# A change to a kernel

A Trainium2 kernel in Tile for eight cores. Each change is traced through the code before it is run; then its result is given, and at the end why.

## The inputs

From the reference program:

~~~python
D_MODEL = 2048
BATCH = 1
SEQ = 128
DEPTH = 1
DEC_BATCH = 1
DEC_SEQ = 512
PAST_LEN = 256
GRID_W = 64
HEAD_DIM = 128
ATTN_WIDTH = D_MODEL // 2
NA_HEADS = ATTN_WIDTH // HEAD_DIM
POOL_WIDTH = D_MODEL - ATTN_WIDTH
POOL_GROUPS = 4
POOL_GROUP_WIDTH = POOL_WIDTH // POOL_GROUPS
POOL_WINDOWS = (2, 4, 8, 16)
MIX_WIDTH = ATTN_WIDTH + POOL_WIDTH
IN_WIDTH = 3 * ATTN_WIDTH + POOL_WIDTH
WIN_R_MAX = 8
WIN_C = 16
STRIP_C = 2 * WIN_C
Q_BLOCK = 128
D_FF = ((8 * D_MODEL + 3 * 256 - 1) // (3 * 256)) * 256
EPS = 1e-6
NEG = -1e30
kernel_name = "hybrid_natten_poolmix_flow_step"
_drawn_inputs = setup_float32
def setup_float32(seed: int = 0) -> dict:
    key = jax.random.key(0)
    ks = jax.random.split(key, 24)
    f32 = jnp.float32
    def nrm(k, shape, scale):
        return jax.random.normal(k, shape, f32) * scale
    def gain(k, shape):
        return 1.0 + 0.05 * jax.random.normal(k, shape, f32)
    return {
        "x_prompt": nrm(ks[0], (BATCH, SEQ, D_MODEL), 1.0),
        "x_sample": nrm(ks[1], (DEC_BATCH, DEC_SEQ, D_MODEL), 1.0),
        "cache_k": nrm(ks[2], (DEC_BATCH, DEPTH, PAST_LEN, NA_HEADS, HEAD_DIM), 1.0),
        "cache_v": nrm(ks[3], (DEC_BATCH, DEPTH, PAST_LEN, NA_HEADS, HEAD_DIM), 1.0),
        "c": nrm(ks[4], (DEC_BATCH, D_MODEL), 1.0),
        "c_ctx": nrm(ks[5], (D_MODEL,), 1.0),
        "w_ada": nrm(ks[6], (DEPTH, D_MODEL, 6 * D_MODEL), 0.5 * D_MODEL ** -0.5),
        "b_ada": nrm(ks[7], (DEPTH, 6 * D_MODEL), 0.02),
        "norm1_g": gain(ks[8], (DEPTH, D_MODEL)),
        "w_in": nrm(ks[9], (DEPTH, D_MODEL, IN_WIDTH), D_MODEL ** -0.5),
        "q_norm_g": gain(ks[10], (DEPTH, HEAD_DIM)),
        "k_norm_g": gain(ks[11], (DEPTH, HEAD_DIM)),
        "rpb": nrm(ks[12], (DEPTH, NA_HEADS, 2 * WIN_R_MAX - 1, 2 * WIN_C - 1), 0.1),
        "w_pool": nrm(ks[13], (DEPTH, POOL_GROUPS, POOL_GROUP_WIDTH, POOL_GROUP_WIDTH), POOL_GROUP_WIDTH ** -0.5),
        "pool_scale": gain(ks[14], (DEPTH, POOL_WIDTH)),
        "out_norm_attn_g": gain(ks[15], (DEPTH, ATTN_WIDTH)),
        "out_norm_pool_g": gain(ks[16], (DEPTH, POOL_WIDTH)),
        "w_out": nrm(ks[17], (DEPTH, MIX_WIDTH, D_MODEL), MIX_WIDTH ** -0.5),
        "norm2_g": gain(ks[18], (DEPTH, D_MODEL)),
        "w_gate": nrm(ks[19], (DEPTH, D_MODEL, D_FF), D_MODEL ** -0.5),
        "w_up": nrm(ks[20], (DEPTH, D_MODEL, D_FF), D_MODEL ** -0.5),
        "w_down": nrm(ks[21], (DEPTH, D_FF, D_MODEL), D_FF ** -0.5),
    }
def setup_float32(seed=0):
    import zlib
    import numpy as np
    out = dict(_drawn_inputs(seed))
    spreads = {}
    factors = {'q_norm_g': 7.568,
     'rpb': 7.637,
     'pool_scale': 5.6,
     'out_norm_attn_g': 5.533,
     'out_norm_pool_g': 5.673,
     'norm2_g': 4.224}
    for name, (base, spread) in spreads.items():
        noise = np.random.default_rng([zlib.crc32(name.encode()), seed]).standard_normal(out[name].shape)
        drawn = base * np.exp(spread * noise) if base else spread * noise
        out[name] = __import__('jax').numpy.asarray(drawn.astype(out[name].dtype))
    for name, factor in factors.items():
        out[name] = (out[name] * factor).astype(out[name].dtype)
    return out
def setup_inputs():
    return {k: jnp.asarray(v).astype(jnp.bfloat16) for k, v in setup_float32(0).items()}
~~~

## The kernel

This version passes the check below. Lines that stand in the diff are not repeated here, as marked.

~~~python
import numpy as np
import ml_dtypes
import concourse.bass as bass
import concourse.tile as tile
from concourse import mybir
BF = mybir.dt.bfloat16
F32 = mybir.dt.float32
AF = mybir.ActivationFunctionType
OP = mybir.AluOpType
AX = mybir.AxisListType
GROUPS = [list(range(8))]
# ... lines 12 to 17 stand in the diff
    return {
        "cache_k": (None, None, None, EIGHT, None),
        "cache_v": (None, None, None, EIGHT, None),
        "rpb": (None, EIGHT, None, None),
        "w_pool": (None, ("core_a", "core_b"), None, "hbm"),
        "pool_scale": (None, EIGHT),
        "out_norm_attn_g": (None, EIGHT),
        "out_norm_pool_g": (None, EIGHT),
        "w_out": (None, None, EIGHT),
        "norm2_g": (None, EIGHT),
        "w_gate": (None, None, EIGHT),
        "w_up": (None, None, EIGHT),
        "w_down": (None, None, EIGHT),
    }
def _bf(a):
    return np.ascontiguousarray(a).astype(ml_dtypes.bfloat16)
def _raw_pos():
    cb, r, c = np.meshgrid(np.arange(4), np.arange(8), np.arange(16), indexing="ij")
    return (r * 64 + cb * 16 + c).reshape(-1)
def _band(length, w):
    t = np.arange(length)
    lo = np.clip(t - w // 2, 0, length)
    hi = np.clip(t + w // 2, 0, length)
    m = np.zeros((length, length), np.float64)
    for i in range(length):
        m[lo[i]:hi[i], i] = 1.0 / (hi[i] - lo[i])
    return m - np.eye(length)
def _band_table():
    raw = _raw_pos()
    rows = []
    for core in range(8):
        w = (2, 4, 8, 16)[core // 2]
        s = _band(512, w)[np.ix_(raw, raw)].reshape(4, 128, 512)
        p = _band(128, w)
        rows.append(np.concatenate([s[0], s[1], s[2], s[3], p], axis=1))
    return _bf(np.stack(rows))
def _mask_tables():
    onehot = np.zeros((16, 128), np.float32)
    for q in range(128):
        onehot[q % 16, q] = 1.0
    mask = []
    for qb in range(4):
        for kt in KEYT[qb]:
            qc = qb * 16 + np.arange(16)[:, None]
            kc = kt * 16 + np.arange(16)[None, :]
            qs = np.clip(qc - 8, 0, 48)
            mask.append(np.where((kc >= qs) & (kc < qs + 16), 0.0, -1e30))
    return _bf(np.concatenate([onehot] + mask, axis=1))
# ... lines 66 to 80 stand in the diff
        tc.psum_pool(name="psum", bufs=1) as pp,
    ):
        def at(off, shape, dt, name, bufs=1):
            return ar.tile(shape, dt, name=name, tag=name, offset=off, bufs=bufs)
        def small(shape, dt, name, bufs=1):
# ... lines 86 to 104 stand in the diff
        V.memset(onesf[:], 1.0)
        ones1 = small([128, 1], BF, "ones1")
        V.memset(ones1[:], 1.0)
# ... lines 108 to 114 stand in the diff
                SP.dma_start(
                    t[:, h * step:(h + 1) * step, :],
                    wada[:, h * step:(h + 1) * step, bass.ds(pid * 256 + j * 2048, 256)],
                )
# ... lines 119 to 190 stand in the diff
        V.tensor_scalar(ce[:], ce[:], 1.0, None, OP.add)
        V.reciprocal(ce[:], ce[:])
        sc = small([128, 16, 2], BF, "sc")
        V.tensor_tensor(
            sc[:].rearrange("p k c -> p c k"),
            ce[:].rearrange("p (c k) -> p c k", c=2),
# ... lines 197 to 214 stand in the diff
                V.tensor_scalar(adaS[:, j, t, :], ps[:, 0:2], vb[:, 2 * j + t:2 * j + t + 1], None, OP.add)
# ... lines 216 to 287 stand in the diff
        V.tensor_copy(ckT[:], tpc[:, 0:256])
        pay_a = [small([128, 390], BF, "pay_a0"), small([128, 260], BF, "pay_a1")]
        moff = {}
        o = 128
        for qb in range(4):
            moff[qb] = o
            o += 16 * len(KEYT[qb])
        def attention(t):
            ps = ps_big()
            if t == 4:
                nloc, n = 128, 128
                PE.matmul(ps[:, 0:128], lhsT=qT[:, 4, :], rhs=kT[:, 4, :], start=True, stop=True)
            else:
                kts = KEYT[t]
                nk = len(kts)
                nloc = nk * 128
                n = nloc + 256
                PE.matmul(ps[:, 0:nloc], lhsT=qT[:, t, :],
                          rhs=kT[:, kts[0]:kts[0] + nk, :], start=True, stop=False)
                b0 = 16 + (kts[0] - t) * 16
# ... lines 308 to 314 stand in the diff
                    PE.matmul(ps[:, nloc:nloc + 256], lhsT=qT[:, t, :], rhs=ckT[:], start=True, stop=True)
                else:
                    for i in range(2):
                        PE.matmul(ps[:, nloc + i * 128:nloc + (i + 1) * 128], lhsT=qT[:, t, :],
# ... lines 319 to 325 stand in the diff
            tp = ps_tp()
# ... lines 327 to 335 stand in the diff
                else:
                    vv = cv[:, i - nloc // 128, :]
                PE.matmul(po[:, 0:128], lhsT=vv, rhs=pT[:, i * 128:(i + 1) * 128], start=i == 0, stop=i == nt - 1)
            ch = 0 if t in CHUNKS[0] else 1
            i = CHUNKS[ch].index(t)
            pay = pay_a[ch]
# ... lines 342 to 372 stand in the diff
                PE.matmul(ps[:, 0:512], lhsT=ut[:, t, c * 128:(c + 1) * 128],
                          rhs=band[:, t * 512:(t + 1) * 512], start=t == 0, stop=t == 3)
            PE.matmul(ps[:, 512:640], lhsT=ut[:, 4, c * 128:(c + 1) * 128], rhs=band[:, 2048:2176],
                      start=True, stop=True)
            V.tensor_copy(dT[:, c, :], ps[:, 0:640])
        ps = ps_big()
# ... lines 379 to 400 stand in the diff
                    PE.matmul(ps[:, t * 128:(t + 1) * 128], lhsT=onesf[:], rhs=dg[:], start=True, stop=True)
                S.activation(rowg[:, gi, c, :], ps[:, 0:256], AF.Copy)
        s2 = small([128, 2, 2], F32, "s2")
        for t in range(2):
            V.tensor_scalar(s2[:, t, :], adaS[:, 4, t, :], 1.0, vb[:, 12 + t:13 + t], OP.add, OP.mult)
        wg = at(0, [128, 16, 704], BF, "wg")
# ... lines 407 to 426 stand in the diff
        rP = small([128, 5], F32, "rP")
        V.tensor_reduce(rP[:], evp[:, :, 640:650].bitcast(F32).rearrange("p r t -> p t r"), AX.X, OP.add)
        S.activation(rP[:], rP[:], AF.Ln, scale=1.0 / 1024, bias=eps[:, 0:1])
        S.activation(rP[:], rP[:], AF.Exp, scale=-0.5)
        for ch, toks in enumerate(CHUNKS):
            nt = len(toks)
            W = widths[ch]
            rA = small([128, 3], F32, "rA", bufs=2)
            V.tensor_reduce(
                rA[:, 0:nt], eva[ch][:, :, nt * 128:nt * 130].bitcast(F32).rearrange("p r t -> p t r"),
                AX.X, OP.add)
            S.activation(rA[:, 0:nt], rA[:, 0:nt], AF.Ln, scale=1.0 / 1024, bias=eps[:, 0:1])
            S.activation(rA[:, 0:nt], rA[:, 0:nt], AF.Exp, scale=-0.5)
# ... lines 440 to 446 stand in the diff
                for r in range(8):
                    PE.matmul(pa[:, 256:512], lhsT=evp[:, r, t * 128:(t + 1) * 128], rhs=w_out[:, 8 + r, :],
                              start=r == 0, stop=r == 7)
                ta = small([128, 256], F32, "ta", bufs=2)
                S.activation(ta[:], pa[:, 0:256], AF.Copy, scale=rA[:, i:i + 1])
                V.scalar_tensor_tensor(ta[:], pa[:, 256:512], rP[:, t:t + 1], ta[:], OP.mult, OP.add)
                V.tensor_tensor(ta[:], ta[:], rowg[:, 0, cnd, :], OP.mult)
                V.tensor_tensor(x1[:, t, :], ta[:], xs[:, t, :], OP.add)
                x1b = small([128, 256], BF, "x1b", bufs=2)
                S.activation(x1b[:], x1[:, t, :], AF.Copy)
                junk2 = small([128, 256], BF, "junk2", bufs=2)
                S.activation(junk2[:], x1[:, t, :], AF.Square, accum_out=ss2[:, i:i + 1])
                tp = ps_tp()
                for dt_ in range(2):
                    PE.transpose(tp[:, dt_ * 128:(dt_ + 1) * 128], x1b[:, dt_ * 128:(dt_ + 1) * 128], ident)
                for dt_ in range(2):
                    V.tensor_scalar(pay3[ch][:, dt_ * W + i * 128:dt_ * W + (i + 1) * 128],
# ... lines 464 to 476 stand in the diff
            n = nt * 128
            G.memset(aw[ch][64:128, 5, :], 0.0)
            r2 = small([128, 3], F32, "r2", bufs=2)
            V.tensor_reduce(
                r2[:, 0:nt], ev3[ch][:, :, 2 * W:2 * W + 2 * nt].bitcast(F32).rearrange("p r t -> p t r"),
# ... lines 482 to 493 stand in the diff
                    ps = ps_big()
                    m = 64 if ft == 5 else 128
                    if ft == 5:
                        for k in range(16):
                            PE.matmul(ps[:, 0:W], lhsT=wh[:, k, :],
                                      rhs=ev3[ch][:, k // 2, (k % 2) * W:(k % 2) * W + W],
                                      start=k == 0, stop=k == 15)
                        gp, up = ps[0:64, 0:512], ps[64:128, 0:512]
                        rbu = rb[64:128, :]
                    else:
                        for (wt, o2) in ((wg, 0), (wu, 512)):
                            for k in range(16):
                                PE.matmul(ps[:, o2:o2 + W], lhsT=wt[:, k, ft * 128:(ft + 1) * 128],
                                          rhs=ev3[ch][:, k // 2, (k % 2) * W:(k % 2) * W + W],
                                          start=k == 0, stop=k == 15)
                        gp, up = ps[:, 0:512], ps[:, 512:1024]
                        rbu = rb
# ... lines 511 to 547 stand in the diff
                        m = 64 if ft == 5 else 128
                        for r in range(8):
                            PE.matmul(pd[:, 0:256], lhsT=arv[ch][grp][0:m, r, slot, i * 128:(i + 1) * 128],
                                      rhs=wd[0:m, r, ft, :], start=j == 0, stop=j == 47)
                            j += 1
                ty = small([128, 256], F32, "ta", bufs=2)
# ... lines 554 to 560 stand in the diff
                else:
                    SP.dma_start(ys_view[:, t * 16:(t + 1) * 16, :], fin[:].rearrange("p r f -> p (r f)"))
~~~

## The check

Each version is built for the chip and then run in the instruction-level simulator with its race detector on. The run must end, and the outputs must be finite and agree with the reference within bounds. A version can fail by a data race, a semaphore race, a deadlock, NaN or inf, wrong values, a read of memory that it has not written, or a refusal by the build. The simulator fills memory that was never written with NaN and refuses most reads of bytes that still belong to an earlier tile. Tile gives a tile its slot at its first write; tiles of one tag take their slots in the order in which the code first writes them, while other ready work may be reordered; a deadlock over slots is found when the kernel is built.

## Change 1, to the kernel above

~~~diff
--- before.py
+++ after.py
@@ -12,6 +12,11 @@
 EIGHT = ("core_a", "core_b", "hbm")
 K = 1024
 EPS = 1e-6
+P2 = 48 * K
+PH = 69 * K
+P3 = 90 * K
+P4 = 122 * K
+P5 = 147 * K
 KEYT = {0: [0, 1], 1: [0, 1, 2], 2: [1, 2, 3], 3: [2, 3]}
 CHUNKS = ([4, 0, 1], [2, 3])
 def input_shard_spec():
@@ -66,15 +71,16 @@
 def kernel(tc: tile.TileContext, ins: dict, outs: list) -> None:
     nc = tc.nc
     V, S, G, PE, SP = nc.vector, nc.scalar, nc.gpsimd, nc.tensor, nc.sync
-    consts = nc.inline_tensor(
-        _bf(np.concatenate([np.eye(128), np.eye(128)[::-1]], axis=1)), name="c_ident"
-    )
-    identf_c = nc.inline_tensor(np.eye(128, dtype=np.float32), name="c_identf")
-    mask_c = nc.inline_tensor(_mask_tables(), name="c_mask")
+    cc_np = np.zeros((128, 800), np.float32)
+    cc_np[:, 0:128] = np.eye(128)
+    cc_np[:, 128:256] = np.eye(128)[::-1]
+    cc_np[0:16, 256:544] = _mask_tables().astype(np.float32)
+    consts_np = _bf(cc_np)
+    consts_np[:, 544:800] = np.ascontiguousarray(np.eye(128, dtype=np.float32)).view(ml_dtypes.bfloat16)
+    consts = nc.inline_tensor(consts_np, name="c_all")
     band_c = nc.inline_tensor(_band_table(), name="c_band")
     zero_c = nc.inline_tensor(_bf(np.zeros((1, 512))), name="c_zero")
     rpb_pad = nc.dram_tensor("rpb_pad", [1, 512], BF)
-    pid = nc.partition_id()
     with (
         tc.sbuf_pool(name="arena", bufs=1) as ar,
         tc.sbuf_pool(name="keep", bufs=1) as kp,
@@ -86,19 +92,34 @@
             return kp.tile(shape, dt, name=name, tag=name, bufs=bufs)
         def ps_big():
             return pp.tile([128, 1024], F32, name="ps_s", tag="s", bufs=2)
-        def ps_mm(shape=(128, 512), dt=F32):
-            return pp.tile(list(shape), dt, name="ps_mm", tag="mm", bufs=2)
+        def ps_po():
+            return pp.tile([128, 512], F32, name="ps_po", tag="po", bufs=1)
+        def ps_fill():
+            return pp.tile([128, 512], F32, name="ps_fill", tag="fill", bufs=1)
         def ps_tp(shape=(128, 1024), dt=BF):
             return pp.tile(list(shape), dt, name="ps_tp", tag="tp", bufs=2)
+        def gather(dst, src, stream):
+            dst, src = dst.bitcast(F32), src.bitcast(F32)
+            with tc.collective(replica_groups=GROUPS, shared_outs=[dst], sems=1, stream=stream) as cc:
+                inc = cc.remote_dma_broadcast_einops(
+                    dst, src, remote_sem=cc.sems[0], repeat="R p f -> S p R f")
+                cc.wait_inc(cc.sems[0], inc, acquire=[dst])
+                return cc.last_trigger
         S.preload_act_table_set("natural_log_exp_and_others")
         vecA = small([48, 128], BF, "vecA")
         SP.dma_start(vecA[0:16, :], ins["c"][:].rearrange("o (k p) -> (o k) p", p=128))
         SP.dma_start(vecA[16:32, :], ins["c_ctx"][:].rearrange("(k p) -> k p", p=128))
-        SP.dma_start(vecA[32:48, :], ins["norm1_g"][:].rearrange("o (k p) -> (o k) p", p=128))
-        cid = small([128, 256], BF, "cid")
-        S.dma_start(cid[:], consts[:])
-        ident = cid[:, 0:128]
-        jrev = cid[:, 128:256]
+        cst = small([128, 800], BF, "cst")
+        G.dma_start(cst[:], consts[:])
+        ident = cst[:, 0:128]
+        jrev = cst[:, 128:256]
+        mk = cst[0:16, 256:544]
+        identf = cst[:, 544:800].bitcast(F32)
+        G.dma_start(vecA[32:48, :], ins["norm1_g"][:].rearrange("o (k p) -> (o k) p", p=128))
+        pid = nc.partition_id()
+        x80 = at(P4, [80, 2048], BF, "x80")
+        SP.dma_start(x80[0:64, :], ins["x_sample"][0][bass.ds(pid * 64, 64), :])
+        SP.dma_start(x80[64:80, :], ins["x_prompt"][0][bass.ds(pid * 16, 16), :])
         eps = small([128, 1], F32, "eps")
         V.memset(eps[:], EPS)
         onesf = small([128, 128], F32, "onesf")
@@ -108,7 +129,7 @@
         wada = ins["w_ada"][:].rearrange("o (k p) n -> (o p) k n", p=128)
         ada = {}
         def load_ada(j, parts=2):
-            t = at(64 * K, [128, 16, 256], BF, "ada", bufs=4)
+            t = at(P3, [128, 16, 256], BF, "ada", bufs=4)
             ada[j] = t
             step = 16 // parts
             for h in range(parts):
@@ -119,72 +140,29 @@
         load_ada(1)
         load_ada(0)
         vecB = small([19, 128], BF, "vecB")
-        S.dma_start(
+        G.dma_start(
             vecB[0:12, :],
             ins["b_ada"][:].rearrange("o (j r t p) -> (o j) r t p", j=6, r=8, t=2)[:, bass.ds(pid, 1), :, :],
         )
-        S.dma_start(vecB[12:14, :], ins["norm2_g"][:].rearrange("o (t p) -> (o t) p", p=128))
+        G.dma_start(vecB[12:14, :], ins["norm2_g"][:].rearrange("o (t p) -> (o t) p", p=128))
         for i, n in enumerate(["out_norm_attn_g", "pool_scale", "out_norm_pool_g", "q_norm_g", "k_norm_g"]):
-            S.dma_start(vecB[14 + i:15 + i, :], ins[n][:])
-        xs_view = ins["x_sample"][0].rearrange("(r c) d -> r c d", c=64)
-        x_tiles = {}
-        order = [4, 0, 1, 2, 3]
-        def load_x(t):
-            xt = at(0, [128, 2048], BF, "x", bufs=3)
-            x_tiles[t] = xt
-            if t == 4:
-                SP.dma_start(xt[:], ins["x_prompt"][0])
-            else:
-                SP.dma_start(xt[:], xs_view[:, t * 16:(t + 1) * 16, :])
-        for t in order[:2]:
-            load_x(t)
-        win = ins["w_in"][:].rearrange("o (k p) (j n) -> (o p) k j n", p=128, j=4)
+            G.dma_start(vecB[14 + i:15 + i, :], ins[n][:])
         winu = ins["w_in"][:].rearrange("o (k p) n -> (o p) k n", p=128)
-        w_qkv = at(20 * K, [128, 16, 384], BF, "w_qkv")
-        w_u = at(32 * K, [128, 16, 256], BF, "w_u")
-        for h in range(4):
+        w_qkv = at(P2, [128, 16, 384], BF, "w_qkv")
+        w_u = at(P2 + 12 * K, [128, 16, 256], BF, "w_u")
+        def load_qkv(h):
+            out = []
             for j in range(3):
-                SP.dma_start(
+                out.append(SP.dma_start(
                     w_qkv[:, 4 * h:4 * h + 4, j * 128:(j + 1) * 128],
                     winu[:, 4 * h:4 * h + 4, bass.ds(pid * 128 + j * 1024, 128)],
-                )
-        for t in order[2:]:
-            load_x(t)
-        for h in range(2):
-            SP.dma_start(
-                w_u[:, 8 * h:8 * h + 8, :],
-                winu[:, 8 * h:8 * h + 8, bass.ds((pid // 2) * 256 + 3072, 256)],
-            )
-        mk = at(159008, [16, 288], BF, "mk")
-        S.dma_start(mk[:], mask_c[:])
-        chunk = at(158464, [128, 265], BF, "chunk")
-        rp = rpb_pad[:]
-        S.dma_start(rp, zero_c[:])
-        S.dma_start(rp[:, 16:16 + 465], ins["rpb"][:].rearrange("o h a b -> (o h) (a b)"))
-        S.dma_start(chunk[:], bass.AP(rp.tensor, 0, [[31, 8], [1, 16], [1, 265]]))
-        kgb = small([128, 128], BF, "kgb")
-        kg_ap = ins["k_norm_g"][:]
-        S.dma_start(kgb[:], bass.AP(kg_ap.tensor, 0, [[0, 128], [1, 128]]))
-        ck = at(156928, [128, 2, 128], BF, "ck")
-        S.dma_start(ck[:], ins["cache_k"][:].rearrange("a b (t p) h d -> (a b p) t (h d)", p=128))
-        cv = at(157440, [128, 2, 128], BF, "cv")
-        S.dma_start(cv[:], ins["cache_v"][:].rearrange("a b (t p) h d -> (a b p) t (h d)", p=128))
-        identf = small([128, 128], F32, "identf")
-        S.dma_start(identf[:], identf_c[:])
-        load_ada(2)
-        load_ada(4)
-        band = at(130 * K, [128, 2176], BF, "band")
-        SP.dma_start(band[:], band_c[:][bass.ds(pid, 1), :, :].rearrange("o p f -> (o p) f"))
-        wp = small([128, 2, 128], BF, "wp")
-        SP.dma_start(wp[:], ins["w_pool"][:].rearrange("a b (t p) e -> (a b p) t e", p=128))
-        load_ada(3)
-        w_out = at(122 * K, [128, 16, 256], BF, "w_out")
-        SP.dma_start(w_out[:], ins["w_out"][:].rearrange("o (k p) n -> (o p) k n", p=128))
-        load_ada(5)
+                ))
+            return out
+        load_qkv(0)
         ptA = ps_tp((128, 48))
-        PE.transpose(ptA[:], vecA[:], cid[0:48, 0:48])
+        PE.transpose(ptA[:, 0:32], vecA[0:32, :], cst[0:32, 0:32])
         cT = small([128, 48], F32, "cT")
-        V.tensor_copy(cT[:], ptA[:])
+        V.tensor_copy(cT[:, 0:32], ptA[:, 0:32])
         ce = small([128, 32], F32, "ce")
         V.tensor_scalar(ce[:], cT[:, 0:32], -80.0, None, OP.max)
         S.activation(ce[:], ce[:], AF.Exp, scale=-1.0)
@@ -197,18 +175,42 @@
             cT[:, 0:32].rearrange("p (c k) -> p c k", c=2),
             OP.mult,
         )
-        ptB = ps_tp((128, 20))
-        PE.transpose(ptB[:, 0:19], vecB[:], cid[0:19, 0:19])
+        xn = at(P4 + 4 * K, [80, 2048], BF, "xn")
+        r1 = small([80, 1], F32, "r1")
+        S.activation(xn[:], x80[:], AF.Square, accum_out=r1[:])
+        S.activation(r1[:], r1[:], AF.Ln, scale=1.0 / 2048, bias=eps[0:80, 0:1])
+        S.activation(r1[:], r1[:], AF.Exp, scale=-0.5)
+        V.tensor_scalar(xn[:], x80[:], r1[:, 0:1], None, OP.mult)
+        payA = at(P4 + 8 * K, [128, 16, 48], BF, "payA")
+        payB = at(P4 + 10 * K, [128, 16, 32], BF, "payB")
+        for half in range(2):
+            tp = ps_tp()
+            for kk in range(8):
+                k = half * 8 + kk
+                PE.transpose(tp[:, kk * 80:(kk + 1) * 80], xn[:, k * 128:(k + 1) * 128], cst[0:80, 0:80])
+            tv = tp[:, 0:640].rearrange("p (k f) -> p k f", f=80)
+            ks = slice(half * 8, half * 8 + 8)
+            V.tensor_copy(payA[:, ks, 0:32], tv[:, :, 0:32])
+            S.activation(payA[:, ks, 32:48], tv[:, :, 64:80], AF.Copy)
+            V.tensor_copy(payB[:, ks, :], tv[:, :, 32:64])
+        hA = at(P4 + 11 * K, [128, 8, 768], BF, "hA")
+        hB = at(P4, [128, 8, 512], BF, "hB")
+        hM = at(PH, [128, 16, 640], BF, "hM")
+        trig = gather(hA[:], payA[:].rearrange("p k f -> p (k f)"), "xA")
+        ptB = ps_tp((128, 36))
+        PE.transpose(ptB[:, 0:19], vecB[:], cst[0:19, 0:19])
+        PE.transpose(ptB[:, 20:36], vecA[32:48, :], cst[32:48, 32:48])
         vb = small([128, 19], F32, "vb")
         V.tensor_copy(vb[:], ptB[:, 0:19])
+        V.tensor_copy(cT[:, 32:48], ptB[:, 20:36])
         qs = small([128, 1], F32, "qs")
-        V.tensor_scalar(qs[:], vb[:, 17:18], 128.0 ** -0.5, None, OP.mult)
+        V.scalar_tensor_tensor(qs[:], vb[:, 17:18], 128.0 ** -0.5, vb[:, 18:19], OP.mult, OP.mult)
         psop = small([128, 1], F32, "psop")
         V.tensor_tensor(psop[:], vb[:, 15:16], vb[:, 16:17], OP.mult)
         adaS = small([128, 6, 2, 2], F32, "adaS")
         def ada_mm(j):
             for t in range(2):
-                ps = ps_mm()
+                ps = ps_fill()
                 for k in range(16):
                     PE.matmul(ps[:, 0:2], lhsT=ada[j][:, k, t * 128:(t + 1) * 128],
                               rhs=sc[:, k, :], start=k == 0, stop=k == 15)
@@ -216,72 +218,104 @@
         ada_mm(1)
         ada_mm(0)
         ev1 = small([128, 8, 8], F32, "ev1")
-        with tc.collective(replica_groups=GROUPS, shared_outs=[ev1[:]], sems=1, stream="e1") as cc:
-            inc = cc.remote_dma_broadcast_einops(
-                ev1[:], adaS[:, 0:2, :, :].rearrange("p j t c -> p (j t c)"),
-                remote_sem=cc.sems[0], repeat="R p f -> S p R f")
-            cc.wait_inc(cc.sems[0], inc, acquire=[ev1[:]])
+        gather(ev1[:], adaS[:, 0:2, :, :].rearrange("p j t c -> p (j t c)"), "e1")
+        gather(hB[:], payB[:].rearrange("p k f -> p (k f)"), "xB")
         s1 = small([128, 2, 16], F32, "s1")
         for c in range(2):
             V.scalar_tensor_tensor(
                 s1[:, c, :].rearrange("p (r t) -> p r t", t=2),
                 ev1[:, :, 4 + c:8:2], 1.0,
                 cT[:, 32:48].rearrange("p (r t) -> p r t", t=2), OP.add, OP.mult)
+        for h in range(1, 4):
+            for ld in load_qkv(h):
+                tc.add_manual_dep(ld.ins, trig.ins.name, mybir.DependencyInfo(
+                    mybir.DependencyClass.NoSync, mybir.DependencyReason.DATA), reason="queue order")
+        for h in range(2):
+            SP.dma_start(
+                w_u[:, 8 * h:8 * h + 8, :],
+                winu[:, 8 * h:8 * h + 8, bass.ds((pid // 2) * 256 + 3072, 256)],
+            )
+        chunk = at(P5 + 27 * K, [128, 265], BF, "chunk")
+        rp = rpb_pad[:]
+        G.dma_start(rp, zero_c[:])
+        G.dma_start(rp[:, 16:16 + 465], ins["rpb"][:].rearrange("o h a b -> (o h) (a b)"))
+        G.dma_start(chunk[:], bass.AP(rp.tensor, 0, [[31, 8], [1, 16], [1, 265]]))
+        kgb = small([128, 128], BF, "kgb")
+        kg_ap = ins["k_norm_g"][:]
+        G.dma_start(kgb[:], bass.AP(kg_ap.tensor, 0, [[0, 128], [1, 128]]))
+        ck = at(P5 + 28 * K, [128, 2, 128], BF, "ck")
+        SP.dma_start(ck[:], ins["cache_k"][:].rearrange("a b (t p) h d -> (a b p) t (h d)", p=128))
+        cv = at(P5 + 28 * K + 512, [128, 2, 128], BF, "cv")
+        SP.dma_start(cv[:], ins["cache_v"][:].rearrange("a b (t p) h d -> (a b p) t (h d)", p=128))
+        load_ada(2)
+        load_ada(4)
+        band = at(P5 + 8 * K, [128, 2176], BF, "band")
+        SP.dma_start(band[:], band_c[:][bass.ds(pid, 1), :, :].rearrange("o p f -> (o p) f"))
+        wp = small([128, 2, 128], BF, "wp")
+        SP.dma_start(wp[:], ins["w_pool"][:].rearrange("a b (t p) e -> (a b p) t e", p=128))
+        w_out = at(P5, [128, 16, 256], BF, "w_out")
+        SP.dma_start(w_out[:], ins["w_out"][:].rearrange("o (k p) n -> (o p) k n", p=128))
+        load_ada(3)
         xs = small([128, 5, 256], BF, "xs")
-        hT = {}
-        ss1 = small([128, 5], F32, "ss1")
-        for t in order:
-            xt = x_tiles[t]
-            xn = at(12 * K, [128, 2048], BF, "xn", bufs=2)
-            S.activation(xn[:], xt[:], AF.Square, accum_out=ss1[:, t:t + 1])
-            r1 = small([128, 1], F32, "r1", bufs=2)
-            S.activation(r1[:], ss1[:, t:t + 1], AF.Ln, scale=1.0 / 2048, bias=eps[:, 0:1])
-            S.activation(r1[:], r1[:], AF.Exp, scale=-0.5)
-            V.tensor_scalar(xn[:], xt[:], r1[:, 0:1], None, OP.mult)
-            G.tensor_copy(xs[:, t, :], xt[:, bass.ds(pid * 256, 256)])
-            h = at(40 * K, [128, 16, 128], BF, "hT", bufs=5)
-            hT[t] = h
-            cnd = 1 if t == 4 else 0
-            for half in range(2):
-                tp = ps_tp()
-                for kk in range(8):
-                    k = half * 8 + kk
-                    PE.transpose(tp[:, kk * 128:(kk + 1) * 128], xn[:, k * 128:(k + 1) * 128], ident)
-                for kk in range(8):
-                    k = half * 8 + kk
-                    scl = s1[:, cnd, k:k + 1]
-                    sft = ev1[:, k // 2, (k % 2) * 2 + cnd:(k % 2) * 2 + cnd + 1]
-                    if kk % 8 in (0, 2, 3, 5, 6):
-                        V.tensor_scalar(h[:, k, :], tp[:, kk * 128:(kk + 1) * 128], scl, sft, OP.mult, OP.add)
-                    else:
-                        S.activation(h[:, k, :], tp[:, kk * 128:(kk + 1) * 128], AF.Identity, scale=scl, bias=sft)
-        qT = at(152064, [128, 5, 128], BF, "qT")
-        kT = at(153344, [128, 5, 128], BF, "kT")
-        vt = at(154624, [128, 5, 128], BF, "vt")
+        xs_view = ins["x_sample"][0].rearrange("(r c) d -> r c d", c=64)
+        for t in (4, 0, 1, 2, 3):
+            if t == 4:
+                SP.dma_start(xs[:, t, :], ins["x_prompt"][0][:, bass.ds(pid * 256, 256)])
+            else:
+                SP.dma_start(xs[:, t, :], xs_view[:, t * 16:(t + 1) * 16, bass.ds(pid * 256, 256)])
+        hA4 = hA[:].rearrange("p r (k f) -> p r k f", f=48)
+        hB4 = hB[:].rearrange("p r (k f) -> p r k f", f=32)
+        def modulate(dst, src, k, cnd, eng):
+            scl = s1[:, cnd, k:k + 1]
+            sft = ev1[:, k // 2, (k % 2) * 2 + cnd:(k % 2) * 2 + cnd + 1]
+            if eng is V:
+                V.tensor_scalar(dst, src, scl, sft, OP.mult, OP.add)
+            else:
+                S.activation(dst, src, AF.Identity, scale=scl, bias=sft)
+        def modulate_pair(src4, k, t0, eng):
+            modulate(hM[:, k, t0 * 128:t0 * 128 + 256].rearrange("p (b r c) -> p b r c", b=2, c=16),
+                     src4[:, :, k, 0:32].rearrange("p r (b c) -> p b r c", b=2), k, 0, eng)
+        def hview(t, k):
+            return hM[:, k, t * 128:(t + 1) * 128]
+        qT = at(P5 + 20 * K, [128, 5, 128], BF, "qT")
+        kT = at(P5 + 20 * K + 1280, [128, 5, 128], BF, "kT")
+        vt = at(P5 + 20 * K + 2560, [128, 5, 128], BF, "vt")
         pay_p = small([128, 906], BF, "pay_p")
-        for t in order:
-            ps = ps_big()
-            for k in range(16):
-                PE.matmul(ps[:, 0:384], lhsT=hT[t][:, k, :], rhs=w_qkv[:, k, :], start=k == 0, stop=k == 15)
+        def qkv_post(t, ps):
             junk = small([128, 128], BF, "junk", bufs=2)
             st = small([128, 2], F32, "st", bufs=2)
             S.activation(junk[:], ps[:, 0:128], AF.Square, accum_out=st[:, 0:1])
             S.activation(junk[:], ps[:, 128:256], AF.Square, accum_out=st[:, 1:2])
             S.activation(st[:], st[:], AF.Ln, scale=1.0 / 128, bias=eps[:, 0:1])
             S.activation(st[:], st[:], AF.Exp, scale=-0.5)
-            qk = at(155904, [128, 256], BF, "qk", bufs=2)
+            qk = at(P5 + 24 * K, [128, 256], BF, "qk", bufs=2)
             V.tensor_scalar(qk[:, 0:128], ps[:, 0:128], st[:, 0:1], None, OP.mult)
             V.tensor_scalar(qk[:, 128:256], ps[:, 128:256], st[:, 1:2], None, OP.mult)
-            V.tensor_copy(vt[:, t, :], ps[:, 256:384])
+            S.activation(vt[:, t, :], ps[:, 256:384], AF.Copy)
             tp = ps_tp()
             PE.transpose(tp[:, 0:128], qk[:, 0:128], ident)
             PE.transpose(tp[:, 128:256], qk[:, 128:256], ident)
-            V.tensor_scalar(qT[:, t, :], tp[:, 0:128], qs[:, 0:1], None, OP.mult)
-            V.tensor_scalar(kT[:, t, :], tp[:, 128:256], vb[:, 18:19], None, OP.mult)
+            V.tensor_copy(qT[:, t, :], tp[:, 0:128])
+            V.tensor_scalar(kT[:, t, :], tp[:, 128:256], qs[:, 0:1], None, OP.mult)
             if t == 4:
-                V.tensor_tensor(pay_p[:, 650:778], qk[:, 128:256], kgb[:], OP.mult)
+                G.tensor_tensor(pay_p[:, 650:778], qk[:, 128:256], kgb[:], OP.mult)
                 G.tensor_copy(pay_p[:, 778:906], vt[:, 4, :])
-        ckT = at(157952, [128, 256], BF, "ckT")
+        pq = {4: ps_big(), 0: ps_big(), 1: ps_fill()}
+        for k in range(16):
+            modulate(hM[:, k, 512:640].rearrange("p (r c) -> p r c", c=16), hA4[:, :, k, 32:48], k, 1, S)
+            modulate_pair(hA4, k, 0, V)
+            for t in (4, 0, 1):
+                PE.matmul(pq[t][:, 0:384], lhsT=hview(t, k), rhs=w_qkv[:, k, :], start=k == 0, stop=k == 15)
+        for t in (4, 0, 1):
+            qkv_post(t, pq[t])
+        pq = {2: ps_big(), 3: ps_big()}
+        for k in range(16):
+            modulate_pair(hB4, k, 2, V if k % 5 < 3 else S)
+            for t in (2, 3):
+                PE.matmul(pq[t][:, 0:384], lhsT=hview(t, k), rhs=w_qkv[:, k, :], start=k == 0, stop=k == 15)
+        for t in (2, 3):
+            qkv_post(t, pq[t])
+        ckT = at(P5 + 29 * K, [128, 256], BF, "ckT")
         tpc = ps_tp()
         for i in range(2):
             PE.transpose(tpc[:, i * 128:(i + 1) * 128], ck[:, i, :], ident)
@@ -308,7 +342,7 @@
                 c3 = chunk[:]
                 bias_ap = bass.AP(c3.tensor, c3.offset + b0, [list(c3.ap[0]), [16, nk], [31, 8], [1, 16]])
                 PE.matmul(ps[:, 0:nloc], lhsT=jrev, rhs=bias_ap, start=False, stop=False)
-                m3 = mk[:]
+                m3 = mk
                 mask_ap = bass.AP(m3.tensor, m3.offset + moff[t], [list(m3.ap[0]), [16, nk], [0, 8], [1, 16]])
                 PE.matmul(ps[:, 0:nloc], lhsT=mk[:, 0:128], rhs=mask_ap, start=False, stop=True)
                 if nk == 2:
@@ -319,7 +353,7 @@
                                   rhs=ckT[:, i * 128:(i + 1) * 128], start=True, stop=True)
             nm = small([128, 2], F32, "nm", bufs=2)
             V.tensor_reduce(nm[:, 0:1], ps[:, 0:n], AX.X, OP.max, negate=True)
-            p = at(146944, [128, 640], BF, "p", bufs=2)
+            p = at(P5 + 15 * K, [128, 640], BF, "p", bufs=2)
             S.activation(p[:, 0:n], ps[:, 0:n], AF.Exp, bias=nm[:, 0:1], accum_out=nm[:, 1:2])
             V.reciprocal(nm[:, 1:2], nm[:, 1:2])
             V.tensor_scalar(p[:, 0:n], p[:, 0:n], nm[:, 1:2], None, OP.mult)
@@ -327,9 +361,9 @@
             nt = n // 128
             for i in range(nt):
                 PE.transpose(tp[:, i * 128:(i + 1) * 128], p[:, i * 128:(i + 1) * 128], ident)
-            pT = at(149504, [128, 640], BF, "pT", bufs=2)
+            pT = at(P5 + 17 * K + 512, [128, 640], BF, "pT", bufs=2)
             V.tensor_copy(pT[:, 0:n], tp[:, 0:n])
-            po = ps_mm()
+            po = ps_po()
             for i in range(nt):
                 if i * 128 < nloc:
                     vv = vt[:, 4 if t == 4 else KEYT[t][i], :]
@@ -342,31 +376,25 @@
             S.activation(pay[:, i * 128:(i + 1) * 128], po[:, 0:128], AF.Copy, scale=vb[:, 14:15])
             sq = small([128, 128], BF, "sq", bufs=2)
             S.activation(sq[:], po[:, 0:128], AF.Square)
-            pst = ps_mm()
+            pst = po[:, 256:512]
             PE.matmul(pst[:, 0:1], lhsT=sq[:], rhs=ones1[:], start=True, stop=True)
             so = len(CHUNKS[ch]) * 128 + 2 * i
             V.tensor_copy(pay[:, so:so + 2].bitcast(F32), pst[:, 0:1])
-        def gather(dst, src, stream):
-            dst, src = dst.bitcast(F32), src.bitcast(F32)
-            with tc.collective(replica_groups=GROUPS, shared_outs=[dst], sems=1, stream=stream) as cc:
-                inc = cc.remote_dma_broadcast_einops(
-                    dst, src, remote_sem=cc.sems[0], repeat="R p f -> S p R f")
-                cc.wait_inc(cc.sems[0], inc, acquire=[dst])
-        eva = [at(96 * K, [128, 8, 390], BF, "eva0"), at(103 * K, [128, 8, 260], BF, "eva1")]
-        evp = at(107 * K + 512, [128, 8, 906], BF, "evp")
+        eva = [at(P4 + 14 * K + 512, [128, 8, 390], BF, "eva0"), at(P4 + 20 * K + 768, [128, 8, 260], BF, "eva1")]
+        evp = at(P4, [128, 8, 906], BF, "evp")
         for t in CHUNKS[0]:
             attention(t)
         gather(eva[0][:], pay_a[0][:], "e2a")
         for t in CHUNKS[1]:
             attention(t)
         gather(eva[1][:], pay_a[1][:], "e2b")
-        ut = at(136 * K, [128, 5, 256], BF, "ut")
-        for t in order:
-            ps = ps_mm()
+        ut = at(P5 + 12 * K + 512, [128, 5, 256], BF, "ut")
+        for t in (4, 0, 1, 2, 3):
+            ps = ps_fill()
             for k in range(16):
-                PE.matmul(ps[:, 0:256], lhsT=hT[t][:, k, :], rhs=w_u[:, k, :], start=k == 0, stop=k == 15)
+                PE.matmul(ps[:, 0:256], lhsT=hview(t, k), rhs=w_u[:, k, :], start=k == 0, stop=k == 15)
             S.activation(ut[:, t, :], ps[:, 0:256], AF.Copy)
-        dT = at(139 * K, [128, 2, 640], BF, "dT")
+        dT = small([128, 2, 640], BF, "dT")
         for c in range(2):
             ps = ps_big()
             for t in range(4):
@@ -379,22 +407,24 @@
         for (a, b) in ((0, 512), (512, 640)):
             for c in range(2):
                 PE.matmul(ps[:, a:b], lhsT=wp[:, c, :], rhs=dT[:, c, a:b], start=c == 0, stop=c == 1)
-        sqp = at(142 * K, [128, 640], BF, "sqp")
+        sqp = small([128, 640], BF, "sqp")
         S.activation(sqp[:], ps[:, 0:640], AF.Square, scale=vb[:, 15:16])
         V.tensor_scalar(pay_p[:, 0:640], ps[:, 0:640], psop[:, 0:1], None, OP.mult)
-        pst = ps_mm()
+        pst = ps_fill()
         for t in range(5):
             PE.matmul(pst[:, t:t + 1], lhsT=sqp[:, t * 128:(t + 1) * 128], rhs=ones1[:], start=True, stop=True)
         V.tensor_copy(pay_p[:, 640:650].bitcast(F32), pst[:, 0:5])
         gather(evp[:], pay_p[:], "e2p")
         SP.dma_start(outs[2][0, 0].rearrange("t h d -> t (h d)"), evp[:, :, 650:778])
         SP.dma_start(outs[3][0, 0].rearrange("t h d -> t (h d)"), evp[:, :, 778:906])
-        for j in (2, 4, 3, 5):
+        for j in (2, 4, 3):
             ada_mm(j)
-        rowg = at(61440, [128, 2, 2, 256], F32, "rowg")
+        load_ada(5)
+        ada_mm(5)
+        rowg = small([128, 2, 2, 256], F32, "rowg")
         for gi, j in enumerate((2, 5)):
             for c in range(2):
-                ps = ps_mm()
+                ps = ps_fill()
                 for t in range(2):
                     dg = small([128, 128], F32, "dg", bufs=2)
                     V.tensor_scalar(dg[:], identf[:], adaS[:, j, t, c:c + 1], None, OP.mult)
@@ -407,20 +437,20 @@
         wu = at(22 * K, [128, 16, 704], BF, "wu")
         gsrc = ins["w_gate"][:].rearrange("o (k p) n -> (o p) k n", p=128)
         usrc = ins["w_up"][:].rearrange("o (k p) n -> (o p) k n", p=128)
-        for (a, b) in ((0, 256), (256, 704)):
+        for (a, b) in ((0, 256), (256, 512), (512, 704)):
             SP.dma_start(wg[:, :, a:b], gsrc[:, :, a:b])
             SP.dma_start(wu[:, :, a:b], usrc[:, :, a:b])
         wh = at(44 * K, [128, 16, 128], BF, "wh")
         G.tensor_copy(wh[:, :, 0:64], wg[:, :, 640:704])
         G.tensor_copy(wh[:, :, 64:128], wu[:, :, 640:704])
-        wd = at(64 * K, [128, 8, 6, 256], BF, "wd")
+        wd = at(P3, [128, 8, 6, 256], BF, "wd")
         dsrc = ins["w_down"][:].rearrange("o (r f) n -> (o r) f n", r=8)
         for r in range(8):
             SP.dma_start(wd[:, r, 0:5, :], dsrc[r, 0:640, :].rearrange("(t p) n -> p t n", p=128))
         SP.dma_start(wd[0:64, :, 5, :], dsrc[:, 640:704, :].rearrange("r p n -> p r n"))
         x1 = small([128, 5, 256], F32, "x1")
         pay3 = [small([128, 778], BF, "pay3a"), small([128, 516], BF, "pay3b")]
-        ev3 = [at(156 * K, [128, 8, 778], BF, "ev3a"), at(168 * K + 512, [128, 8, 516], BF, "ev3b")]
+        ev3 = [at(P2, [128, 8, 778], BF, "ev3a"), at(P2 + 12 * K + 512, [128, 8, 516], BF, "ev3b")]
         widths = (386, 256)
         for t in range(2):
             V.tensor_copy(pay3[0][:, t * 386 + 384:t * 386 + 386], adaS[:, 3, t, :])
@@ -440,7 +470,7 @@
             ss2 = small([128, 3], F32, "ss2", bufs=2)
             for i, t in enumerate(toks):
                 cnd = 1 if t == 4 else 0
-                pa = ps_mm()
+                pa = ps_big()
                 for r in range(8):
                     PE.matmul(pa[:, 0:256], lhsT=eva[ch][:, r, i * 128:(i + 1) * 128], rhs=w_out[:, r, :],
                               start=r == 0, stop=r == 7)
@@ -464,13 +494,13 @@
                                     tp[:, dt_ * 128:(dt_ + 1) * 128], s2[:, dt_, cnd:cnd + 1], None, OP.mult)
             V.tensor_copy(pay3[ch][:, 2 * W:2 * W + 2 * nt].bitcast(F32), ss2[:, 0:nt])
             gather(ev3[ch][:], pay3[ch][:], "e3%d" % ch)
-        aw = [at(48 * K, [128, 6, 384], BF, "awA"), at(53 * K, [128, 6, 256], BF, "awB")]
+        aw = [at(P5 + 19 * K, [128, 6, 384], BF, "awA"), at(P5 + 24 * K, [128, 6, 256], BF, "awB")]
         arv = [
-            [at(96 * K, [128, 8, 3, 384], BF, "arA0"), at(114 * K, [128, 8, 3, 384], BF, "arA1")],
-            [at(132 * K, [128, 8, 3, 256], BF, "arB0"), at(144 * K, [128, 8, 3, 256], BF, "arB1")],
+            [at(PH, [128, 8, 3, 384], BF, "arA0"), at(P5, [128, 8, 3, 384], BF, "arA1")],
+            [at(P4, [128, 8, 3, 256], BF, "arB0"), at(P4 + 12 * K + 256, [128, 8, 3, 256], BF, "arB1")],
         ]
         bgu = small([128, 6, 2, 2], F32, "bgu")
-        FT = ([5, 0, 1], [2, 3, 4])
+        FT = ([0, 1, 2], [3, 4, 5])
         for ch, toks in enumerate(CHUNKS):
             nt = len(toks)
             W = widths[ch]
@@ -482,12 +512,12 @@
                 AX.X, OP.add)
             S.activation(r2[:, 0:nt], r2[:, 0:nt], AF.Ln, scale=1.0 / 2048, bias=eps[:, 0:1])
             S.activation(r2[:, 0:nt], r2[:, 0:nt], AF.Exp, scale=-0.5)
-            pr = ps_mm()
+            pr = ps_po()
             for i in range(nt):
                 dg = small([128, 128], F32, "dg", bufs=2)
                 V.tensor_scalar(dg[:], identf[:], r2[:, i:i + 1], None, OP.mult)
                 PE.matmul(pr[:, i * 128:(i + 1) * 128], lhsT=onesf[:], rhs=dg[:], start=True, stop=True)
-            rb = at(57344, [128, 384], F32, "rb", bufs=2)
+            rb = at(P5 + 27 * K, [128, 384], F32, "rb", bufs=2)
             S.activation(rb[:, 0:n], pr[:, 0:n], AF.Copy)
             for grp in range(2):
                 for slot, ft in enumerate(FT[grp]):
@@ -511,37 +541,25 @@
                     if ch == 0:
                         V.tensor_copy(bgu[0:m, ft, 0, :], gp[:, 384:386])
                         V.tensor_copy(bgu[0:m, ft, 1, :], up[:, 384:386])
-                    g1 = at(90112, [128, 384], F32, "g1", bufs=2)
-                    u1 = at(93184, [128, 384], F32, "u1", bufs=2)
-                    sg = at(96256, [128, 384], BF, "sg", bufs=2)
+                    g1 = at(P3 + 24 * K, [128, 384], F32, "g1", bufs=2)
+                    u1 = at(P3 + 27 * K, [128, 384], F32, "u1", bufs=2)
+                    sg = at(P3 + 30 * K, [128, 384], BF, "sg", bufs=2)
                     V.tensor_tensor(g1[0:m, 0:n], gp[:, 0:n], rb[0:m, 0:n], OP.mult)
                     V.tensor_tensor(u1[0:m, 0:n], up[:, 0:n], rbu[:, 0:n], OP.mult)
                     spans = ((0, 128, 1), (128, 384, 0)) if ch == 0 else ((0, 256, 0),)
                     for (a, b, cnd) in spans:
                         S.activation(sg[0:m, a:b], g1[0:m, a:b], AF.Silu, bias=bgu[0:m, ft, 0, cnd:cnd + 1])
                         V.scalar_tensor_tensor(
-                            aw[ch][0:m, grp * 3 + slot, a:b] if False else aw[ch][0:m, ft, a:b],
+                            aw[ch][0:m, ft, a:b],
                             u1[0:m, a:b], bgu[0:m, ft, 1, cnd:cnd + 1], sg[0:m, a:b], OP.add, OP.mult)
                 dst = arv[ch][grp]
-                if grp == 0:
-                    pieces = ((0, 5), (1, 0))
-                    with tc.collective(replica_groups=GROUPS, shared_outs=[dst[:]], sems=1,
-                                       stream="e4%d%d" % (ch, grp)) as cc:
-                        inc = cc.remote_dma_broadcast_einops(
-                            dst[:, :, 0, :], aw[ch][:, 5, :], remote_sem=cc.sems[0], repeat="R p f -> S p R f")
-                        inc += cc.remote_dma_broadcast_einops(
-                            dst[:, :, 1:3, :].rearrange("p r t f -> p r (t f)"),
-                            aw[ch][:, 0:2, :].rearrange("p t f -> p (t f)"),
-                            remote_sem=cc.sems[0], repeat="R p f -> S p R f")
-                        cc.wait_inc(cc.sems[0], inc, acquire=[dst[:]])
-                else:
-                    gather(dst[:].rearrange("p r t f -> p r (t f)"),
-                           aw[ch][:, 2:5, :].rearrange("p t f -> p (t f)"), "e4%d%d" % (ch, grp))
+                gather(dst[:].rearrange("p r t f -> p r (t f)"),
+                       aw[ch][:, 3 * grp:3 * grp + 3, :].rearrange("p t f -> p (t f)"), "e4%d%d" % (ch, grp))
         ys_view = outs[1][0].rearrange("(r c) d -> r c d", c=64)
         for ch, toks in enumerate(CHUNKS):
             for i, t in enumerate(toks):
                 cnd = 1 if t == 4 else 0
-                pd = ps_mm()
+                pd = ps_po() if i % 2 == 0 else ps_fill()
                 j = 0
                 for grp in range(2):
                     for slot, ft in enumerate(FT[grp]):
@@ -554,7 +572,7 @@
                 V.tensor_tensor(ty[:], pd[:, 0:256], rowg[:, 1, cnd, :], OP.mult)
                 fo = small([128, 256], BF, "fo", bufs=2)
                 V.tensor_tensor(fo[:], ty[:], x1[:, t, :], OP.add)
-                fin = at(156 * K + (ch * 3 + i) * 4 * K, [128, 8, 256], BF, "fin%d" % t)
+                fin = at((ch * 3 + i) * 4 * K, [128, 8, 256], BF, "fin%d" % t)
                 gather(fin[:], fo[:], "e5%d" % t)
                 if t == 4:
                     SP.dma_start(outs[0][0], fin[:].rearrange("p r f -> p (r f)"))
~~~

### Trace

1. Hunks in order.
- New offsets P2 to P5; one constant tensor `cst` carries identity, reversal, mask and fp32 identity.
- PSUM tags become s (2 × 2 banks), po 1, fill 1, tp 2. `gather` moves up and returns a trigger.
- Each core loads 80 tokens into `x80`; many loads move to the G queue. `load_ada` moves to P3.
- `vecA` is transposed in two parts, the second into `ptB`.
- Local RMS norm, then gathers xA and xB into `hA` and `hB`.
- `qs` now multiplies both gains. `modulate` fills `hM`; the QKV loop is k-outer; `qT` is a plain copy and `kT` takes `qs`.
- `mk` is a slice; `p`, `pT`, `ut`, `eva`, `evp` move; `pst` lives inside `po`; `dT`, `sqp`, `rowg` move to the keep pool.
- ada 5 loads late; weights, `ev3`, `aw`, `arv`, `rb`, `fin` move; FT order changes; the e4 gather is uniform.

2. PSUM. s takes 2 × 4 KiB, or 4 banks; po 1, fill 1, tp 2: 8 banks in all. `pq` holds two s slots and fill. The second `pq` waits for the first posts, which need only tp. ada_mm(1) and (0) use fill before that. No circular wait appears.

3. Constants. `_mask_tables()` has 128 + 10 × 16 = 288 columns, filling 256:544. The fp32 identity viewed as bf16 is 256 columns, filling 544:800; its byte offset 1088 is a multiple of 4, so `identf` is aligned. `m3.offset + moff[t]` starts from the slice's own offset. Rows 0:16 are written by the one DMA.

4. Sharding. Core r holds grid row r, 64 columns. `payA` takes columns 0:32 plus 16 prompt tokens, 48 per k; 16 × 48 = 768 matches `hA`. `payB` takes 32:64; 16 × 32 = 512 matches `hB`. At k=0, t0=0, `modulate_pair` maps (r, b, c) to b, r, c, which is `_raw_pos` order. At k=7 the shift is `ev1[:, 3, 2+cnd]`; at k=15 it is `ev1[:, 7, 2+cnd]`. At t0=2 the target is columns 256:512, and the prompt fills 512:640. All 640 columns are written.

5. Arena overlap in time. `hB` covers 122–130K, over `x80` and `xn`; both are read by the transposes that feed `payA` and `payB`, before xB. `hA` is 133–145K. `evp` ends at byte 139424, before `eva0` at 139776; `eva0` ends at 146016, before `eva1` at 146176, which ends at 150336, below P5 = 150528. `ev3` lies over the QKV weights and `w_u` after their last matmuls. `arA0` lies over `hM`, last read by the `ut` matmuls. `arA1` covers 147–165K, over `w_out`, whose readers are in the earlier chunk loop. `fin` reuses `wg` after both FT loops. Each reuse follows the older tile's last reader in code order, and Tile orders it by the release.

6. Space. Arena top is `rb`: 174K + 2 × 1536 = 181248 bytes. The large keep tiles are x1 5120, rowg 4096, xs 2560, dT 2560, ta 2048, pay_p 1812, cst 1600, pay3a 1556, sqp 1280 and pay3b 1032. Add pay_a 1300; dg, x1b, junk2 and fo 1024 each; junk, sq, onesf and wp 512 each; and about 2100 of small tiles. The keep sum is about 33.1 KB, near 33.6 KB padded to 32 bytes. The total is near 214.3 to 214.8 KB, against about 208 KiB = 212992 that the Trainium skill's SBUF page gives as approximate. That is 1.3 to 1.8 KB over. The printed lines do not show the builder's exact reserve or how an offset pool is sized, so a refusal is a real risk but not proved.

7. `ptB`. `PE.transpose(ptB[:, 0:19], vecB[:], cst[0:19, 0:19])` uses rows from 0; `PE.transpose(ptB[:, 20:36], vecA[32:48, :], cst[32:48, 32:48])` uses rows from 32. Column 20 is word-aligned, and the odd count 19 zeroes only column 19. Can the two collide? The Trainium skill's PSUM page says that TensorE writes from different row tiles must not reach one bank together. Both write one bank in all quadrants, with only queue order between them. This stays a hazard for the chip; whether the detector sees two TensorE writes is not shown.

8. `pst = po[:, 256:512]`. The matmul needs `sq`, written by the Square that reads `po`. A start flag clears bits, not data, so `po[:, 0:128]` survives; same-bank accesses of the Copy and this matmul are ordered by Tile's bank tracking.

9. The gain. Before: `qT = q · q_g · 128^-0.5` and `kT = k · k_g`. Now `qs` = q_g · 128^-0.5 · k_g, `V.tensor_copy(qT[:, t, :], tp[:, 0:128])` and `kT` times `qs`. Locally the product per dimension is unchanged. Does every reader of `qT` meet a scaled key? `PE.matmul(ps[:, nloc:nloc + 256], lhsT=qT[:, t, :], rhs=ckT[:], ...)` does not: `V.tensor_copy(ckT[:], tpc[:, 0:256])` is unchanged and copies raw `cache_k`. The split branch for three key tiles reads the same `ckT`.

10. Size. `q_norm_g` is about 7.568, and 7.568 / 11.31 = 0.669. Normalised q against unit-normal cached keys gave scores of spread 11.31 × 0.669 ≈ 7.6; they now spread about 11.3. Each cached score is about 1.49 times too large in one softmax with unchanged local scores. For t = 0 to 3 weight moves strongly to the cached keys. The maximum is subtracted, so values stay finite. Tile 4 has no cached keys and is right.

11. Rest. FT [0,1,2],[3,4,5] matches `aw[ch][:, 3*grp:3*grp+3]`. ft 5 fills rows 0:64, and `G.memset` clears 64:128. `wg` pieces cover 0:704 before `wh` reads 640:704. `pd` alternates po and fill. ada 5's slot frees after an earlier `ada_mm`.

12. Weighing. The missing factor on cached scores holds on every schedule and reaches the sample output. A build refusal over space, or a report on `ptB`, would come earlier but rests on behaviour not printed. The forecast is finite but wrong values.

Verdict before the run: it gives wrong values (chance of passing: 3 in 100).

### Result

The version was refused by the build.

~~~text
ValueError: Not enough space for pool "keep" with 32.78125 kb per partition, max_allocated=0 in MemoryType.SB. There was 30.84375 kb per partition left
Pool allocated at kernel.py:104
~~~

## Trying a fix

Step 6's space risk: "keep" wants 32.78125 KB, 30.84375 KB remains, 1984 bytes short. `dT` and `sqp` (3840 bytes) fit over `w_qkv`, dead before both. Also mended: step 9's `ckT` gets the q gain and 128^-0.5; step 7's shared bank is split by tile `ptN`.

~~~diff
--- before.py
+++ after.py
@@ -198,10 +198,11 @@
         hM = at(PH, [128, 16, 640], BF, "hM")
         trig = gather(hA[:], payA[:].rearrange("p k f -> p (k f)"), "xA")
-        ptB = ps_tp((128, 36))
+        ptB = ps_tp((128, 20))
         PE.transpose(ptB[:, 0:19], vecB[:], cst[0:19, 0:19])
-        PE.transpose(ptB[:, 20:36], vecA[32:48, :], cst[32:48, 32:48])
+        ptN = ps_tp((128, 16))
+        PE.transpose(ptN[:], vecA[32:48, :], cst[32:48, 32:48])
         vb = small([128, 19], F32, "vb")
         V.tensor_copy(vb[:], ptB[:, 0:19])
-        V.tensor_copy(cT[:, 32:48], ptB[:, 20:36])
+        V.tensor_copy(cT[:, 32:48], ptN[:])
         qs = small([128, 1], F32, "qs")
         V.scalar_tensor_tensor(qs[:], vb[:, 17:18], 128.0 ** -0.5, vb[:, 18:19], OP.mult, OP.mult)
@@ -320,5 +321,5 @@
         for i in range(2):
             PE.transpose(tpc[:, i * 128:(i + 1) * 128], ck[:, i, :], ident)
-        V.tensor_copy(ckT[:], tpc[:, 0:256])
+        V.tensor_scalar(ckT[:], tpc[:, 0:256], vb[:, 17:18], 128.0 ** -0.5, OP.mult, OP.mult)
         pay_a = [small([128, 390], BF, "pay_a0"), small([128, 260], BF, "pay_a1")]
         moff = {}
@@ -395,5 +396,5 @@
                 PE.matmul(ps[:, 0:256], lhsT=hview(t, k), rhs=w_u[:, k, :], start=k == 0, stop=k == 15)
             S.activation(ut[:, t, :], ps[:, 0:256], AF.Copy)
-        dT = small([128, 2, 640], BF, "dT")
+        dT = at(P2, [128, 2, 640], BF, "dT")
         for c in range(2):
             ps = ps_big()
@@ -408,5 +409,5 @@
             for c in range(2):
                 PE.matmul(ps[:, a:b], lhsT=wp[:, c, :], rhs=dT[:, c, a:b], start=c == 0, stop=c == 1)
-        sqp = small([128, 640], BF, "sqp")
+        sqp = at(P2 + 3 * K, [128, 640], BF, "sqp")
         S.activation(sqp[:], ps[:, 0:640], AF.Square, scale=vb[:, 15:16])
         V.tensor_scalar(pay_p[:, 0:640], ps[:, 0:640], psop[:, 0:1], None, OP.mult)
~~~

"keep" falls to 29.03125 KB, under 30.84375 KB, and the arena top stays at 177 KiB. `dT` and `sqp` follow the last QKV matmul and precede `ev3`, so the overlap adds no circular wait. `ptB` and `ptN` fit the two tp slots. Cached scores regain their factor while local ones stay fused. The remaining risk is a fault in the moved gathers or the manual dependencies, which the refusal kept from running. Chance of passing: 70 in 100.

The patched version passed the check.

The pass confirms that the pools now fit and that the patched program's values agree; the patched version was not run on a chip. The patch cures the refusal for the check. `dT` and `sqp` leave the keep pool again, so `ev3` also waits for their last readers. No run tested the `ckT` and `ptN` hunks alone, so neither is proven by this result.

## Why change 1 failed

The rule that decides the case comes from the message: `keep` must fit in what the arena leaves, counted over every `small` tile, padded and multiplied by `bufs`. Before the change `rowg`, `dT` and `sqp` lay at arena offsets below its top, `dT` and `sqp` on bytes that `arB0` takes later and `rowg` on bytes of its own, so they did not raise that top. In `keep` each holds its own bytes throughout, and the arena's top did not fall in return.

On a chip. The build refuses this version, so no program exists and nothing reaches a chip.

The trace in hindsight. Step 6 found the overflow and the last step set it aside. Step 6 had the arena top right at 181248, and wrote that a refusal "is a real risk but not proved", because the printed lines do not show the builder's exact reserve or how an offset pool is sized.

Its shortfall of 1.3 to 1.8 KB was close to the true one. The limit is 212832, 160 bytes below the 208 KiB it used. Summing each printed `small` tile, padded to 32 bytes, gives exactly 33568, so 214816 in all: 1824 over even the looser limit.

The last step itself says that a refusal would come earlier, yet the verdict forecast wrong values, which no run of this version could reach.

Step 5 has a slip that does not change its conclusion. It says that the transposes read both `x80` and `xn`, but they read only `xn`; `x80` is read before them, by the Square and by `V.tensor_scalar(xn[:], x80[:], ...)`.

Steps 9 and 10 stand on the code: cached keys lacked the factor moved off `qT`. Step 7's row-tile hazard also follows from the PSUM page of the Trainium skill. The refusal left both not run, and the patched version has neither.

To carry over. When a change moves buffers from an offset arena into a second pool, add up both pools in bytes with padding and `bufs`. An overrun of the usable SBUF is then the forecast, since the build refuses before any value is computed.
